# A change to a kernel

A Trainium2 kernel in Tile. Each change is traced through the code before it is run; then its result is given, and at the end why.

## The reference

~~~python
import jax, jax.numpy as jnp
from jax import lax
import numpy as np
D_MODEL = 1024
BATCH = 1
SEQ = 1024
DEPTH = 1
DEC_BATCH = 1
DEC_SEQ = 32
PAST_LEN = 1024
CHUNK = 64
GLA_HEADS = 4
GLA_DK = 128
GLA_DV = 256
GLA_KEY = GLA_HEADS * GLA_DK
GLA_VAL = GLA_HEADS * GLA_DV
GLA_RANK = 16
GLA_TAU = 16.0
CONV_DIM = D_MODEL
CONV_W = 3
D_FF = -(-8 * D_MODEL // (3 * 256)) * 256
N_MOD = 6
EPS = 1e-6
IN_SIZES = (GLA_KEY, GLA_KEY, GLA_VAL, GLA_VAL, GLA_RANK, CONV_DIM, CONV_DIM, CONV_DIM, D_MODEL, D_MODEL)
IN_DIM = sum(IN_SIZES)
kernel_name = 'streaming_gla_shortconv_hybrid'
def rmsnorm(x, g):
    xf = x.astype(jnp.float32)
    xf = xf * lax.rsqrt(jnp.mean(xf * xf, axis=-1, keepdims=True) + EPS)
    return (xf * g.astype(jnp.float32)).astype(x.dtype)
def gla_recurrence(q, k, v, la, S0):
    Bn, L = q.shape[0], q.shape[1]
    blk = min(CHUNK, L)
    n = L // blk
    def to_blocks(t):
        return jnp.moveaxis(t.reshape((Bn, n, blk) + t.shape[2:]), 1, 0)
    mask = jnp.tril(jnp.ones((blk, blk), bool))[None, :, :, None, None]
    def step(S, inp):
        qb, kb, vb, lb = inp
        bcum = jnp.cumsum(lb, axis=1)
        diff = bcum[:, :, None] - bcum[:, None]
        decay = jnp.exp(jnp.where(mask, diff, -jnp.inf))
        scores = jnp.einsum('bihd,bjhd,bijhd->bhij', qb, kb, decay)
        o = (jnp.einsum('bhij,bjhv->bihv', scores, vb)
             + jnp.einsum('bihd,bhdv->bihv', qb * jnp.exp(bcum), S))
        blast = bcum[:, -1]
        S = (jnp.exp(blast)[..., None] * S
             + jnp.einsum('bjhd,bjhv->bhdv', kb * jnp.exp(blast[:, None] - bcum), vb))
        return S, o
    S, o = lax.scan(step, S0, (to_blocks(q), to_blocks(k), to_blocks(v), to_blocks(la)))
    o = jnp.moveaxis(o, 0, 1).reshape(Bn, L, GLA_HEADS, GLA_DV)
    return S, o
def causal_conv(u, prev, conv_w, conv_b):
    L = u.shape[1]
    up = jnp.concatenate([prev.astype(u.dtype), u], axis=1)
    y = up[:, 0:L] * conv_w[0] + up[:, 1:L + 1] * conv_w[1] + up[:, 2:L + 2] * conv_w[2] + conv_b
    return y, up[:, L:]
def token_mixer(h, S0, conv_prev, w_in, w_alpha, b_alpha, gla_norm_g, w_gla_out, conv_w, conv_b, w_conv_out, w_o):
    Bn, L, _ = h.shape
    z = h @ w_in
    q, k, v, g, a, cb, cc, ch, ga, gb = jnp.split(z, list(np.cumsum(IN_SIZES)[:-1]), axis=-1)
    q = q.reshape(Bn, L, GLA_HEADS, GLA_DK).astype(jnp.float32) * (GLA_DK ** -0.5)
    k = k.reshape(Bn, L, GLA_HEADS, GLA_DK).astype(jnp.float32)
    v = v.reshape(Bn, L, GLA_HEADS, GLA_DV).astype(jnp.float32)
    la = jax.nn.log_sigmoid((a @ w_alpha + b_alpha).astype(jnp.float32)) / GLA_TAU
    la = la.reshape(Bn, L, GLA_HEADS, GLA_DK)
    S_new, o = gla_recurrence(q, k, v, la, S0.astype(jnp.float32))
    o = o * lax.rsqrt(jnp.mean(o * o, axis=-1, keepdims=True) + EPS) * gla_norm_g.astype(jnp.float32)
    o = o.reshape(Bn, L, GLA_VAL).astype(h.dtype) * jax.nn.silu(g)
    y_a = o @ w_gla_out
    conv, new_buf = causal_conv(cc * ch, conv_prev, conv_w, conv_b)
    y_b = (cb * conv) @ w_conv_out
    merged = jax.nn.sigmoid(ga) * y_a + jax.nn.sigmoid(gb) * y_b
    return merged @ w_o, S_new, new_buf
def layer(x, c, S0, conv_prev, p):
    (w_mod, b_mod, norm1_g, w_in, w_alpha, b_alpha, gla_norm_g, w_gla_out,
     conv_w, conv_b, w_conv_out, w_o, norm2_g, w_ffn_in, w_ffn_out) = p
    mod = (c @ w_mod + b_mod)[:, None, :]
    sh1, sc1, g1, sh2, sc2, g2 = jnp.split(mod, N_MOD, axis=-1)
    h = rmsnorm(x, norm1_g) * (1 + sc1) + sh1
    m, S_new, buf = token_mixer(h, S0, conv_prev, w_in, w_alpha, b_alpha, gla_norm_g, w_gla_out,
                                conv_w, conv_b, w_conv_out, w_o)
    x = x + g1 * m
    h = rmsnorm(x, norm2_g) * (1 + sc2) + sh2
    gt, upv = jnp.split(h @ w_ffn_in, 2, axis=-1)
    x = x + g2 * ((jax.nn.silu(gt) * upv) @ w_ffn_out)
    return x, S_new, buf
def setup_inputs(seed: int = 0) -> dict:
    key = jax.random.key(seed)
    ks = jax.random.split(key, 24)
    f32 = jnp.float32
    D = D_MODEL
    def nrm(k, shape, scale):
        return jax.random.normal(k, shape, f32) * scale
    return {
        'x_prompt': nrm(ks[0], (BATCH, SEQ, D), 1.0),
        'x_sample': nrm(ks[1], (DEC_BATCH, DEC_SEQ, D), 1.0),
        'c_prompt': nrm(ks[2], (BATCH, D), 1.0),
        'c_sample': nrm(ks[3], (DEC_BATCH, D), 1.0),
        'state_gla': nrm(ks[4], (DEPTH, DEC_BATCH, GLA_HEADS, GLA_DK, GLA_DV), 0.5),
        'cache_conv': nrm(ks[5], (DEPTH, DEC_BATCH, CONV_W - 1, CONV_DIM), 1.0),
        'w_mod': nrm(ks[6], (DEPTH, D, N_MOD * D), 0.5 * D ** -0.5),
        'b_mod': nrm(ks[7], (DEPTH, N_MOD * D), 0.02),
        'norm1_g': 1.0 + nrm(ks[8], (DEPTH, D), 0.02),
        'w_in': nrm(ks[9], (DEPTH, D, IN_DIM), D ** -0.5),
        'w_alpha': nrm(ks[10], (DEPTH, GLA_RANK, GLA_KEY), GLA_RANK ** -0.5),
        'b_alpha': nrm(ks[11], (DEPTH, GLA_KEY), 0.02),
        'gla_norm_g': 1.0 + nrm(ks[12], (DEPTH, GLA_DV), 0.02),
        'w_gla_out': nrm(ks[13], (DEPTH, GLA_VAL, D), GLA_VAL ** -0.5),
        'conv_w': nrm(ks[14], (DEPTH, CONV_W, CONV_DIM), CONV_W ** -0.5),
        'conv_b': nrm(ks[15], (DEPTH, CONV_DIM), 0.02),
        'w_conv_out': nrm(ks[16], (DEPTH, CONV_DIM, D), CONV_DIM ** -0.5),
        'w_o': nrm(ks[17], (DEPTH, D, D), D ** -0.5),
        'norm2_g': 1.0 + nrm(ks[18], (DEPTH, D), 0.02),
        'w_ffn_in': nrm(ks[19], (DEPTH, D, 2 * D_FF), D ** -0.5),
        'w_ffn_out': nrm(ks[20], (DEPTH, D_FF, D), D_FF ** -0.5),
        'norm_f_g': 1.0 + nrm(ks[21], (D,), 0.02),
    }
def reference(x_prompt, x_sample, c_prompt, c_sample, state_gla, cache_conv, w_mod, b_mod, norm1_g,
              w_in, w_alpha, b_alpha, gla_norm_g, w_gla_out, conv_w, conv_b, w_conv_out, w_o,
              norm2_g, w_ffn_in, w_ffn_out, norm_f_g):
    Bp = x_prompt.shape[0]
    yp, ys = x_prompt, x_sample
    sp_list, cp_list, ss_list, cs_list = [], [], [], []
    for l in range(DEPTH):
        p = (w_mod[l], b_mod[l], norm1_g[l], w_in[l], w_alpha[l], b_alpha[l], gla_norm_g[l],
             w_gla_out[l], conv_w[l], conv_b[l], w_conv_out[l], w_o[l], norm2_g[l],
             w_ffn_in[l], w_ffn_out[l])
        S0_p = jnp.zeros((Bp, GLA_HEADS, GLA_DK, GLA_DV), jnp.float32)
        buf0_p = jnp.zeros((Bp, CONV_W - 1, CONV_DIM), x_prompt.dtype)
        yp, sp, cp = layer(yp, c_prompt, S0_p, buf0_p, p)
        ys, ss, cs = layer(ys, c_sample, state_gla[l], cache_conv[l], p)
        sp_list.append(sp)
        cp_list.append(cp)
        ss_list.append(ss)
        cs_list.append(cs)
    y_prompt = rmsnorm(yp, norm_f_g)
    y_sample = rmsnorm(ys, norm_f_g)
    state_gla_p = jnp.stack(sp_list)
    cache_conv_p = jnp.stack(cp_list)
    state_gla_s = jnp.stack(ss_list)
    cache_conv_s = jnp.stack(cs_list)
    return (y_prompt, y_sample, state_gla_p, cache_conv_p, state_gla_s, cache_conv_s)
_drawn_inputs = setup_inputs
def setup_inputs(seed=0):
    import zlib
    import numpy as np
    out = dict(_drawn_inputs(seed))
    spreads = {}
    factors = {'b_alpha': 5.162, 'gla_norm_g': 8.0, 'conv_b': 8.0, 'norm2_g': 5.624, 'norm_f_g': 2.766}
    for name, (base, spread) in spreads.items():
        noise = np.random.default_rng([zlib.crc32(name.encode()), seed]).standard_normal(out[name].shape)
        drawn = base * np.exp(spread * noise) if base else spread * noise
        out[name] = __import__('jax').numpy.asarray(drawn.astype(out[name].dtype))
    for name, factor in factors.items():
        out[name] = (out[name] * factor).astype(out[name].dtype)
    return out
~~~

## The kernel

This version passes the check below. Parts that the changes do not touch are left out, as marked.

~~~python
from contextlib import ExitStack
import concourse.bass as bass
import concourse.tile as tile
from concourse import mybir
from concourse._compat import with_exitstack
F32 = mybir.dt.float32
F32R = mybir.dt.float32r
U8 = mybir.dt.uint8
AF = mybir.ActivationFunctionType
ALU = mybir.AluOpType
P = 128
D = 1024
KT = D // P
S = 1024
DS = 32
T = S + DS
NB = 3
BO = (0, 384, 768, T)
BW = 384
H = 4
DK = 128
DV = 256
RANK = 16
DFF = 2816
FT = DFF // P
EPS = 1e-6
QSCALE = DK ** -0.5
ITAU = 1.0 / 16.0
LEVELS = (64, 32, 16, 8, 4, 2, 1)
FC = 6
PARTS = (2, 2, 2, 2)
CW = 264
NCH = T // CW
NE = 7
NDT = 7
DVE_ADD = (5,)
KKB = 3
VSB = 1
EBB = 2
NRM = 5
DGL = 4
SSETS = 1
DTB = 1
ORDER2 = "p0 p1 p2 p3 p4 p5 p6 p7 s0 s1 w0 s2 s3 w1 s4 h0 h1 h2 s5 h3 s6 h4 s7 h5 h6 h7 c1".split()
W_LO = ('dve', 'pool')
W1_LO = ('pool', 'dve', 'pool', 'pool')
ORDER = "x0 w0 c0 m0 x1 c1 m1 x2 w1 x3 c2 m2 x4 w2 w3 g0 c4 c3 g1 x5 m3 m4 x6 x7 s0 s1 g2 g3 c5 m5 c7 c6 m6 g4 m7 g5 g6 g7".split()
Q0, K0, G0, CB0, CC0, CH0, GA0, GB0 = 0, 4, 8, 16, 24, 32, 40, 48
def blk(b):
    return slice(BO[b], BO[b + 1])
def wd(b):
    return BO[b + 1] - BO[b]
def ck(c):
    return slice(c * CW, (c + 1) * CW)
# ... lines 55 to 83 left out
):
    nc = tc.nc
    const = ctx.enter_context(tc.tile_pool(name="const", bufs=1))
    wp = ctx.enter_context(tc.tile_pool(name="wp", bufs=2))
    r1 = ctx.enter_context(tc.tile_pool(name="r1", bufs=16))
    psm = ctx.enter_context(tc.tile_pool(name="psm", bufs=4, space=bass.MemoryType.PSUM))
    psx = ctx.enter_context(tc.tile_pool(name="psx", bufs=4, space=bass.MemoryType.PSUM))
    dram = ctx.enter_context(tc.tile_pool(name="dram", bufs=1, space=bass.MemoryType.DRAM))
    def f(t):
        return t.bitcast(F32)
    q_d = dram.tile([P, H, T], F32, name="q_d")
    k_d = dram.tile([P, H, T], F32, name="k_d")
    b_d = dram.tile([P, H, T], F32, name="b_d")
    v_d = dram.tile([T, H * DV], F32, name="v_d")
    o_d = dram.tile([P, 2 * H, T], F32, name="o_d")
    c_d = [dram.tile([P, T], F32, name=f"c_d{j}") for j in range(KT)]
    mg_d = [dram.tile([P, T], F32, name=f"mg_d{j}") for j in range(KT)]
    sb_d = [dram.tile([P, T], F32, name=f"sb_d{j}") for j in range(KT)]
    ident = const.tile([P, P], F32, name="ident")
    ones = const.tile([P, P], F32, name="ones")
    masks = const.tile([P, 2 * len(LEVELS) + 1, P], U8, name="masks")
    epst = const.tile([P, 1], F32, name="epst")
    bmod = const.tile([P, 48], F32, name="bmod")
    ngs = const.tile([P, 3, KT], F32, name="ngs")
    glag = const.tile([P, 2], F32, name="glag")
    convp = const.tile([P, 4, KT], F32, name="convp")
    balpha = const.tile([P, H], F32, name="balpha")
    mods = const.tile([P, 2, 48], F32, name="mods")
    cco = const.tile([P, 2, KT, 2], F32, name="cco")
    nc.vector.memset(ones, 1.0)
    nc.vector.memset(epst, EPS)
    def mm(ps, lhsT, rhs, start, stop):
        nc.tensor.matmul(ps, lhsT, rhs, start=start, stop=stop)
    def split(raw, hi, lo, hi_eng="act", lo_eng="pool"):
        if hi_eng == "act":
            nc.scalar.copy(hi, raw)
        else:
            nc.vector.tensor_copy(hi, raw)
        if lo_eng == "pool":
            nc.gpsimd.tensor_tensor(lo, raw, f(hi), op=ALU.subtract)
        else:
            nc.vector.tensor_tensor(lo, raw, f(hi), op=ALU.subtract)
    uid = [0]
    def nm(s):
        uid[0] += 1
        return f"{s}_{uid[0]}"
    pin = [False]
    def load(dst, src):
        ins = nc.sync.dma_start(dst, src)
        if pin[0]:
            tc.keep_in_program_order(ins)
    def raw_half(n, w=P):
        return wp.tile([P, n, w], F32, tag="raw", name=nm("raw"), bufs=4)
    def load_w(ap, nk=KT, w=P, hi_eng="act", lo_eng="pool", hl=None):
        if hl is None:
            hi = wp.tile([P, nk, w], F32R, tag="whi", name=nm("whi"), bufs=3)
            lo = wp.tile([P, nk, w], F32R, tag="wlo", name=nm("wlo"), bufs=3)
        else:
            hi, lo = hl
        for k0, k1 in ((0, (nk + 1) // 2), ((nk + 1) // 2, nk)):
            raw = raw_half(k1 - k0, w)
            load(raw, ap[:, k0:k1, :])
            split(raw, hi[:, k0:k1, :], lo[:, k0:k1, :], hi_eng, lo_eng)
        return hi, lo
    def gemm_block(ps, w, act, b, ks):
        hi, lo = w
        n = len(ks)
        for i, k in enumerate(ks):
            ah, al = act[k]
            mm(ps[:, : wd(b)], hi[:, k, :], ah[:, blk(b)], i == 0, False)
            mm(ps[:, : wd(b)], hi[:, k, :], al[:, blk(b)], False, False)
            mm(ps[:, : wd(b)], lo[:, k, :], ah[:, blk(b)], False, i == n - 1)
    def gemm(w, act, evac, nk=KT, blocks=range(NB)):
        for b in blocks:
            ps = psm.tile([P, 512], F32, tag="m", name=nm("ps"))
            gemm_block(ps, w, act, b, list(range(nk)))
            evac(b, ps[:, : wd(b)])
    with tc.tile_pool(name="p1", bufs=1) as p1:
        SL = "s"
        NSL = 9
        cb = p1.tile([P, 2, D], F32, name="cb")
        b1 = const.tile([P, KT], F32, name="b1")
        am1 = const.tile([P, 2, KT], F32, name="am1")
        am2 = const.tile([P, 2, KT], F32, name="am2")
# ... lines 168 to 170 left out
        warm = p1.tile([P, 1], F32, name="warm")
        nc.scalar.activation(warm, epst, AF.Sqrt)
        nc.vector.tensor_scalar(b1, bmod[:, 8:16], 1.0, None, op0=ALU.add)
        def cond(s):
            if s:
                load(cb[:, s, :], c_row[:, s * D : (s + 1) * D].to_broadcast([P, D]))
                return
            crow = p1.tile([1, D], F32, tag="wm", name=nm("crow"), bufs=5)
            load(crow, c_row[:, s * D : (s + 1) * D])
            for i in range(2):
                ps = psm.tile([P, 512], F32, tag="m", name=nm("pscb"))
                mm(ps, ones[0:1, :], crow[:, i * 512 : (i + 1) * 512], True, True)
                nc.vector.tensor_copy(cb[:, s, i * 512 : (i + 1) * 512], ps)
        pin[0] = True
        cond(0)
        def mod_tile(j, s=None):
            wm = p1.tile([P, D], F32, tag="wm", name=nm("wm"), bufs=5)
            load(wm, w_modT[j])
            for st in (0, 1) if s is None else (s,):
                junk = p1.tile([P, D], F32, tag="junk", name=nm("junk"), bufs=1)
                nc.vector.tensor_tensor_reduce(
                    junk, wm, cb[:, st, :], 1.0, 0.0, ALU.mult, ALU.add, mods[:, st, j : j + 1]
                )
        def scale_col(k, s):
            mod_tile(8 + k, s)
            nc.vector.tensor_scalar(
                am1[:, s, k : k + 1], mods[:, s, 8 + k : 9 + k], b1[:, k : k + 1], ngs[:, 0, k : k + 1],
                op0=ALU.add, op1=ALU.mult,
            )
        def shift_col(k, s):
            mod_tile(k, s)
            nc.vector.tensor_tensor(mods[:, s, k : k + 1], mods[:, s, k : k + 1], bmod[:, k : k + 1], op=ALU.add)
        HW = BO[2]
        xs, sqs, xm, ws = [], [], [], []
        ssq0 = p1.tile([P, T], F32, tag="sq", name="ssq0", bufs=4)
        def load_x(k):
            x = p1.tile([P, T], F32, tag=SL, name=f"x{k}", bufs=NSL)
            load(x, xT[k])
            xs.append(x)
            if k == 0:
                nc.scalar.activation(ssq0, x, AF.Square)
                sqs.append(ssq0)
                return
            sq = p1.tile([P, T], F32, tag="sq", name=nm("sq"), bufs=4)
            nc.scalar.activation(sq, x, AF.Square)
            (nc.vector if k in DVE_ADD else nc.gpsimd).tensor_tensor(ssq0, ssq0, sq, op=ALU.add)
        def scaled(k):
            hi, lo = (r1.tile([P, HW], F32R, tag="r1", name=nm("xm")) for _ in range(2))
            nc.scalar.activation(hi, xs[k][:, :HW], AF.Copy, scale=am1[:, 0, k : k + 1])
            nc.vector.scalar_tensor_tensor(
                lo, xs[k][:, :HW], am1[:, 0, k : k + 1], f(hi), op0=ALU.mult, op1=ALU.subtract
            )
            xm.append((hi, lo))
        def kmajor(pss, w3, act, k):
            ah, al = act
            for (i, b), t in pss.items():
                hi, lo = w3[i]
                ps = t[:, : wd(b)]
                mm(ps, hi[:, k, :], ah[:, blk(b)], k == 0, False)
                mm(ps, hi[:, k, :], al[:, blk(b)], False, False)
                mm(ps, lo[:, k, :], ah[:, blk(b)], False, k == KT - 1)
        def banks(keys):
            return {(i, b): ((psm, psx)[b]).tile([P, 512], F32, tag="mx"[b], name=nm("psk")) for i, b in keys}
        msc = p1.tile([P, 9], F32, name="msc")
        nc.gpsimd.memset(msc, 1.0)
        rstds = []
        def sums():
            psq = psx.tile([P, 512], F32, tag="x", name="psq")
            for c in range(9):
                n = min(P, T - c * P)
                for i, sq in enumerate(sqs):
                    mm(psq[:n, c : c + 1], sq[:, c * P : c * P + n], ones[:, 0:1], i == 0, i == len(sqs) - 1)
            nc.scalar.activation(msc[:, 0:8], psq[:, 0:8], AF.Sqrt, bias=epst, scale=1.0 / D)
            nc.scalar.activation(msc[:DS, 8:9], psq[:DS, 8:9], AF.Sqrt, bias=epst[:DS], scale=1.0 / D)
            nc.vector.reciprocal(msc, msc)
        def spread():
            rstd = p1.tile([P, T], F32, tag="sq", name="rstd", bufs=4)
            rstds.append(rstd)
            for c0, c1 in ((0, 4), (4, 8), (8, 9)):
                psb = psx.tile([P, 512], F32, tag="x", name=nm("psb"))
                n = min(P, T - c0 * P)
                for c in range(c0, c1):
                    mm(psb[:, (c - c0) * P : (c - c0) * P + n], msc[:, c : c + 1].to_broadcast([P, P]), ident[:, :n], True, True)
                w = (c1 - c0 - 1) * P + n
                nc.scalar.copy(rstd[:, c0 * P : c0 * P + w], psb[:, :w])
        pss = banks(((0, 0), (0, 1), (1, 0), (1, 1), (2, 0), (2, 1), (3, 0)))
        for item in ORDER:
# ... lines 258 to 264 left out
            elif kind == "w":
                hl = [p1.tile([P, KT, P], F32R, name=nm("hl")) for _ in range(2)] if k == 3 else None
# ... lines 267 to 273 left out
        xsm = p1.tile([P, KT, DS], F32, name="xsm")
        hs = p1.tile([P, KT, 2, DS], F32R, name="hs")
        def modulate_sample(k):
            xr, (hi, lo) = xsm[:, k, :], h[k]
            bias, scale = mods[:, 1, k : k + 1], am1[:, 1, k : k + 1]
            nc.scalar.activation(hi[:, S:T], xr, AF.Identity, bias=bias, scale=scale)
            nc.scalar.activation(xr, xr, AF.Identity, bias=bias, scale=scale)
            nc.vector.tensor_tensor(lo[:, S:T], xr, f(hi[:, S:T]), op=ALU.subtract)
            nc.gpsimd.tensor_copy(hs[:, k, 0, :], f(hi[:, S:T]))
            nc.gpsimd.tensor_copy(hs[:, k, 1, :], f(lo[:, S:T]))
        stk = []
        for i in range(4):
            tag, bufs = ("sq", 4) if i < 3 else (SL, NSL)
            stk.append(p1.tile([P, T], F32, tag=tag, name=nm("st"), bufs=bufs))
# ... lines 288 to 290 left out
        for item in ORDER2:
# ... lines 292 to 300 left out
            else:
                hi, lo = (r1.tile([P, T + 2], F32R, tag="r1", name=nm("h")) for _ in range(2))
# ... lines 303 to 315 left out
        def evac_to(dst_d, hd, scale):
            st = p1.tile([P, T], F32, tag=SL, name=nm("st"), bufs=NSL)
            def ev(b, ps):
                nc.scalar.activation(st[:, blk(b)], ps, AF.Copy, scale=scale)
                if b == NB - 1:
                    nc.scalar.dma_start(dst_d[:, hd, :], st)
            return ev
        pss = banks(((0, 1), (1, 0), (1, 1), (2, 0), (2, 1)))
# ... lines 324 to 332 left out
        war = p1.tile([P, KT, RANK], F32, tag="wm", name="war", bufs=5)
        wa = p1.tile([P, KT, 6, RANK], F32R, name="wa")
# ... lines 335 to 339 left out
        alr = p1.tile([6 * RANK, H * DK], F32, tag="wm", name="alr", bufs=5)
        al = p1.tile([6 * RANK, H * DK], F32R, name="al")
# ... lines 342 to 353 left out
        A = p1.tile([6 * RANK, T], F32R, tag="sq", name="A", bufs=4)
        for b in range(NB):
# ... lines 356 to 358 left out
            ps = psm.tile([P, 512], F32, tag="m", name=nm("psa"))
# ... lines 360 to 369 left out
        for m0, m1 in ((0, 8), (8, 15)):
            mf = p1.tile([P, 8, P], F32, tag="wm", name=nm("mf"), bufs=5)
            nc.scalar.dma_start(mf[:, : m1 - m0, :], masks_in[:, m0:m1, :])
            nc.vector.tensor_copy(masks[:, m0:m1, :], mf[:, : m1 - m0, :])
        cm = p1.tile([P, T], F32, tag=SL, name="cm", bufs=NSL)
        nc.vector.memset(cm, 1.0)
        nc.vector.memset(cm[:, 0 : S + 1 : P], 0.0)
        def decay(hd):
            ta = p1.tile([P, T], F32, tag=SL, name=nm("ta"), bufs=NSL)
            tb = p1.tile([P, T], F32, tag=SL, name=nm("tb"), bufs=NSL)
            for b in range(NB):
                ps = psx.tile([P, 512], F32, tag="x", name=nm("psl"))
# ... lines 382 to 390 left out
            td = p1.tile([P, T], F32, tag=SL, name=nm("td"), bufs=NSL)
# ... lines 392 to 399 left out
        def some_mods(n):
            for _ in range(n):
                if later:
                    mod_tile(later.pop(0))
        def head_tail(i):
            hi, lo = load_w(w_in[K0 + i])
            st = stk[i]
            ps = psm.tile([P, 512], F32, tag="m", name=nm("ps"))
# ... lines 408 to 413 left out
            bc = p1.tile([P, 1], F32, tag="bc", name=nm("bc"), bufs=2)
# ... lines 415 to 419 left out
        def group_tail(i):
            gemm(load_w(w_in[Q0 + i]), h, evq[i], blocks=(2,))
        tails = [(group_tail, i) for i in range(2)] + [(head_tail, i) for i in range(4)]
        for hd in range(H):
            decay(hd)
            vw = []
            for half in range(2):
                hi = wp.tile([P, 4, DV], F32R, tag="whi", name=nm("vhi"), bufs=3)
                lo = wp.tile([P, 4, DV], F32R, tag="wlo", name=nm("vlo"), bufs=3)
# ... lines 429 to 433 left out
            for tt in range(9):
                n = P if tt < 8 else DS
                sl = slice(tt * P, tt * P + n)
                ps = psm.tile([P, 512], F32, tag="m", name=nm("psv"))
# ... lines 438 to 450 left out
                vst = p1.tile([P, DV], F32, tag="vst", name=nm("vst"), bufs=3)
# ... lines 452 to 470 left out
    with tc.tile_pool(name="gl", bufs=1) as gl:
        ones_r = gl.tile([P, P], F32R, name="ones_r")
        nc.vector.tensor_copy(ones_r, ones)
        def mview(mask_index, heads):
            return masks[:, mask_index : mask_index + 1, :].to_broadcast([P, heads, P])
        s_sb = []
        for i in range(SSETS):
            pr = []
            for ab in range(2):
                t = gl.tile([P, H, P], F32, name=f"s_sb{i}{ab}")
# ... lines 481 to 483 left out
        def gt(shape, tag, bufs, dt=F32):
            return gl.tile(shape, dt, tag=tag, name=nm(tag), bufs=bufs)
        def transpose_k(kk):
            pst = psx.tile([P, 512], F32, tag="x", name=nm("pst"))
            for hd in range(H):
                nc.tensor.transpose(pst[:, hd * P : (hd + 1) * P], kk[:, hd, :], ident)
            hi, lo = (gt([P, H, P], "kk", KKB, F32R) for _ in range(2))
            hf, lf = (t.rearrange("p h n -> p (h n)") for t in (hi, lo))
            nc.scalar.copy(hf, pst)
            nc.vector.tensor_tensor(lf, pst, f(hf), op=ALU.subtract)
            return hi, lo
        def split_v(v):
            hi, lo = gt([P, H * DV], "vhi", VSB, F32R), gt([P, H * DV], "vlo", VSB, F32R)
            split(v, hi, lo, "act", "pool")
            return hi, lo
        def state_update(old, decay, kt, v):
            new = gt([P, H, DV], "state", 1) if old is None else old
            (kh, kl), (vh, vl) = kt, v
            for hp in range(2):
                psn = psx.tile([P, 512], F32, tag="x", name=nm("psn"))
# ... lines 504 to 519 left out
        def norm_sq(psos, n):
            sq = [gt([P, 512], "nrm", NRM) for _ in range(2)]
            for hf in range(2):
                nc.scalar.activation(sq[hf][:, :n], psos[hf][:, :n], AF.Square)
            ms = sq[0][:, :n]
            nc.vector.tensor_tensor(ms, ms, sq[1][:, :n], op=ALU.add)
            hi, lo = (gt([P, 512], "nrm", NRM, F32R) for _ in range(2))
            nc.scalar.copy(hi[:, :n], ms)
            nc.gpsimd.tensor_tensor(lo[:, :n], ms, f(hi[:, :n]), op=ALU.subtract)
            return sq + [hi, lo]
        def norm_out(sq, psos, n, dsts):
            ms = sq[0][:, :n]
            pms = psx.tile([P, 512], F32, tag="x", name=nm("pms"))
# ... lines 533 to 552 left out
        def sample():
# ... lines 554 to 575 left out
                def v3(ap):
                    return ap.rearrange("p (n s) -> p n s", s=2 * m)
# ... lines 578 to 599 left out
            for w in (work[:3], work[3:]):
                yield 1
                for kk, qq, mi in w:
                    ps = psx.tile([P, 512], F32, tag="x", name=nm("pss"))
# ... lines 604 to 607 left out
            for hf in range(2):
                pso = psx.tile([P, 512], F32, tag="x", name=nm("psos"))
# ... lines 610 to 614 left out
            pst = psx.tile([P, 512], F32, tag="x", name=nm("psts"))
# ... lines 616 to 622 left out
            for hp in range(2):
                psn = psx.tile([P, 512], F32, tag="x", name=nm("psns"))
# ... lines 625 to 632 left out
        def load_pair(pr):
# ... lines 634 to 637 left out
            BB = gt([P, 2, H, P], "bb", 1)
# ... lines 639 to 656 left out
            def v3(ap):
                return ap.rearrange("p h (n s) -> p (h n) s", s=2 * m)
            def v4(ap):
                return ap.rearrange("p a h (n s) -> p (a h n) s", s=2 * m)
# ... lines 661 to 690 left out
        def prep_diag(pair, ab):
            Z0, Z1, _, _ = pair
            kk, qq = (Z0[:, 0], Z1[:, 1]) if ab == 0 else (Z1[:, 0], Z0[:, 1])
            prod = gt([P, 512], "nrm", NRM)
            hi, lo = (gt([P, 512], "nrm", NRM, F32R) for _ in range(2))
            nc.gpsimd.tensor_tensor(prod.rearrange("p (h n) -> p h n", h=H), kk, qq, op=ALU.mult)
            split(prod, hi, lo, "act", "pool")
            return hi, lo
        def out_chunk(v, sc, qs, state):
            psos = []
            for hf in range(2):
                pso = psx.tile([P, 512], F32, tag="x", name=nm("pso"))
                for hd in range(H):
                    po = pso[:, hd * P : (hd + 1) * P]
                    c0 = hd * DV + hf * P
                    mm(po, v[:, c0 : c0 + P], sc[:, hd, :], True, state is None)
                    if state is not None:
                        mm(po, state[:, hd, hf * P : (hf + 1) * P], qs[:, hd, :], False, True)
                psos.append(pso)
            return psos, norm_sq(psos, 512)
        def finish_chunk(psos, sq, t0):
            oT = gt([P, 2 * H, P], "oT", 1)
            norm_out(sq, psos, 512, [oT[:, hf : 2 * H : 2, :] for hf in range(2)])
            nc.scalar.dma_start(o_d[:, :, t0 : t0 + P], oT)
        def prompt():
# ... lines 716 to 719 left out
            for pr in range(npair):
                Z0, Z1, BB, vs = pair
                SS = s_sb[pr % SSETS]
                for li in range(len(LEVELS)):
# ... lines 724 to 727 left out
                    ps = psx.tile([P, 512], F32, tag="x", name=nm("pslv"))
# ... lines 729 to 737 left out
                for ab in range(2):
                    ps = psx.tile([P, 512], F32, tag="x", name=nm("psdg"))
# ... lines 740 to 757 left out
        UE = T + 4
        def csegs(b):
            out = []
            for lo in range(BO[b], BO[b + 1], P):
                hi = min(lo + P, BO[b + 1])
                def nat(t, o, lo=lo, hi=hi):
                    if lo >= S:
                        return t[:, lo + 2 + o : hi + 2 + o]
                    v = t[:, lo + o : hi + o]
                    return v[:, ::-1] if (lo // P) % 2 else v
                out.append((lo, hi, nat))
            return out
# ... lines 770 to 774 left out
                def ev_cc(b, ps, ccs=ccs):
                    nc.scalar.copy(ccs[:, blk(b)], ps)
                def ev_ch(b, ps, ccs=ccs, u=u):
                    for lo, hi, nat in csegs(b):
                        nc.vector.tensor_tensor(nat(u, 2), ps[:, lo - BO[b] : hi - BO[b]], ccs[:, lo:hi], op=ALU.mult)
# ... lines 780 to 793 left out
                def ev_cb(b, ps, acc=acc, j=j, ccs=ccs):
                    for lo, hi, nat in csegs(b):
                        nc.vector.tensor_tensor(ccs[:, lo:hi], ps[:, lo - BO[b] : hi - BO[b]], nat(acc, 0), op=ALU.mult)
                    if b == NB - 1:
                        nc.scalar.dma_start(c_d[j], ccs[:, :T])
                yield from gemm_steps(load_w(w_in[CB0 + j]), h, ev_cb)
        def gemm_steps(w, act, evac):
            for b in range(NB):
                gemm(w, act, evac, blocks=(b,))
                yield 1
        def gla():
            yield from sample()
            yield from prompt()
# ... lines 807 to 812 left out
    r2 = ctx.enter_context(tc.tile_pool(name="r2", bufs=1))
    def big(i):
        tag, bufs = ("a", 12) if i < 12 else ("x", 8)
        return r2.tile([P, T], F32R, tag=tag, name=nm("g"), bufs=bufs)
    cpair = []
    with tc.tile_pool(name="t3", bufs=1) as t3:
        def bt(b, tag, bufs=2):
            return t3.tile([P, BW], F32, tag=tag, name=nm(tag), bufs=bufs)[:, : wd(b)]
# ... lines 821 to 824 left out
            def ev_g(b, ps, j=j, hi=hi, lo=lo):
                o = bt(b, "o")
                nc.sync.dma_start(o, o_d[:, j, blk(b)])
                sg = bt(b, "t")
                nc.scalar.activation(sg, ps, AF.Silu)
                nc.vector.tensor_tensor(sg, sg, o, op=ALU.mult)
                split(sg, hi[:, blk(b)], lo[:, blk(b)], "act", "dve")
            gemm(load_w(w_in[G0 + j]), h, ev_g)
        for j in range(KT):
            wa, wb = load_w(w_in[GA0 + j]), load_w(w_gla_out[j])
            for b in range(NB):
                psa = psm.tile([P, 512], F32, tag="m", name=nm("ps"))
# ... lines 837 to 839 left out
                psb = psm.tile([P, 512], F32, tag="m", name=nm("ps"))
# ... lines 841 to 844 left out
            def ev_gb(b, ps, j=j):
                sb = bt(b, "sa")
                nc.scalar.activation(sb, ps, AF.Sigmoid)
                nc.scalar.dma_start(sb_d[j][:, blk(b)], sb)
# ... lines 849 to 855 left out
    t4 = ctx.enter_context(tc.tile_pool(name="t4", bufs=1, reuse_waits="tile"))
    def td(dt=F32):
        return t4.tile([P, 2 * CW], dt, tag="d", name=nm("d"), bufs=NDT)
    def te(dt=F32):
        return t4.tile([P, CW], dt, tag="e", name=nm("e"), bufs=NE)
    def gemm_cols(ps, w, act, ks):
        hi, lo = w
        n = len(ks)
        for i, k in enumerate(ks):
            ah, al = act(k)
            mm(ps, hi[:, k, :], ah, i == 0, False)
            mm(ps, hi[:, k, :], al, False, False)
            mm(ps, lo[:, k, :], ah, False, i == n - 1)
    def psc():
        return psm.tile([P, 512], F32, tag="m", name=nm("ps"))[:, :CW]
    mp = [
        [tuple(r1.tile([P, 4, CW], F32R, tag="r1", name=nm("mp")) for _ in range(2)) for _ in range(2)]
# ... lines 873 to 886 left out
    x1_d = [dram.tile([P, T], F32, name=f"x1_d{j}") for j in range(KT)]
    ssq = [None] * NCH
    ops = [[None] * 7 for _ in range(2)]
    WQ = (CW + 2, CW)
    def segments(c0, c1):
        return [(lo, hi, s) for lo, hi, s in ((c0, min(c1, S), 0), (max(c0, S), c1, 1)) if lo < hi]
    x1c = {}
    def out_proj(j, w, c, first):
        x1 = te()
        x1c[j, c] = x1
        nc.sync.dma_start(x1, xT[j][:, ck(c)])
        ps = psc()
# ... lines 899 to 905 left out
        if first:
            ssq[c] = te()
            nc.scalar.activation(ssq[c], x1, AF.Square)
        else:
            q2 = te()
            nc.scalar.activation(q2, x1, AF.Square)
            nc.gpsimd.tensor_tensor(ssq[c], ssq[c], q2, op=ALU.add)
    def inv_rms(ssqs, n, r):
        ps = psx.tile([P, 512], F32, tag="x", name=nm("pss"))
        for i, part in enumerate(ssqs):
            mm(ps[:, :n], ones, part, i == 0, i == len(ssqs) - 1)
        nc.scalar.activation(r, ps[:, :n], AF.Sqrt, bias=epst, scale=1.0 / D)
        nc.vector.reciprocal(r, r)
        return r
    B11, B21, B22, T4, T1, T2, T3 = range(7)
    def make_ops(q):
        n = 0
        for i in (B11, B21, T2, T3, T1, B22, T4):
            ops[q][i] = []
            for _ in range(2):
                sh = [P, 4, WQ[q]]
                if q == 0 and n < 12:
                    t = r2.tile(sh, F32R, tag="a", name=nm("op"), bufs=12)
                elif q == 0 or n < 6:
                    t = r2.tile(sh, F32R, tag="x", name=nm("op"), bufs=8)
                else:
                    t = r1.tile(sh, F32R, tag="r1", name=nm("op"))
                ops[q][i].append(t)
                n += 1
    def put(q, i, ks, cols, src, lo_eng=None):
        hi, lo = (t[:, ks, cols] for t in ops[q][i])
        nc.scalar.copy(hi, src)
        (lo_eng or nc.vector).tensor_tensor(lo, src, f(hi), op=ALU.subtract)
    def seven(q, ks, cols, b11, b12, b21, b22, t1, t2, t3_, t4_):
        put(q, B11, ks, cols, b11)
# ... lines 941 to 956 left out
    def raw_op(j, c):
        q, e, r, k = c // 2, c % 2, j // 4, j % 4
        if (q, r, k) not in raws:
            raws[q, r, k] = td()
        t = raws[q, r, k][:, e * CW : (e + 1) * CW]
        x1 = x1c.pop((j, c))
        for lo, hi, s in segments(c * CW, (c + 1) * CW):
            sl = slice(lo - c * CW, hi - c * CW)
            nc.vector.tensor_scalar(t[:, sl], x1[:, sl], am2[:, s, j : j + 1], None, op0=ALU.mult)
    def prep(q, k):
        ra, rb = raws.pop((q, 0, k)), raws.pop((q, 1, k))
        ta, tb = td(), td()
        yield from seven(
            q, k, slice(0, CW), ra[:, :CW], ra[:, CW:], rb[:, :CW], rb[:, CW:],
            ta[:, :CW], ta[:, CW:], tb[:, :CW], tb[:, CW:],
        )
    def prep_shift():
        t = td().rearrange("p (i k n) -> p i k n", i=8, n=2)[:, :, :4, :]
        def quarter(r, s):
            return sh2[s][:, 4 * r : 4 * r + 4].rearrange("p (k n) -> p k n", n=1).to_broadcast([P, 4, 2])
        b = [quarter(r, s) for r in range(2) for s in range(2)]
        yield from seven(0, slice(0, 4), slice(CW, CW + 2), *b, *(t[:, i] for i in range(4)))
    pend = []
    def some_prep(n):
        while pend and n > 0:
            if next(pend[0], 0) == 0:
                pend.pop(0)
            n -= 1
    def out_pass(q):
        cs = (2 * q, 2 * q + 1)
        for j in (0, 4, 1, 5, 2, 6, 3, 7):
            w = load_w(w_o[j])
            for c in cs:
                out_proj(j, w, c, j == 0)
                raw_op(j, c)
                some_prep(2)
            if j >= 4:
                pend.append(prep(q, j - 4))
# ... lines 995 to 997 left out
    rs = r1.tile([P, T], F32, tag="r1", name="rs")
# ... lines 999 to 1005 left out
    a_d = [dram.tile([P, T], F32, name=f"a_d{i}") for i in range(FT)]
    gran = [0]
    def granule(src, lo_eng):
        gran[0] += 1
        tag = ("whi", "wlo")[gran[0] % 2]
        t = wp.tile([P, KT, P], F32R, tag=tag, name=nm("wg"), bufs=3)
        hi, lo = t[:, :4, :], t[:, 4:, :]
        nc.scalar.copy(hi, src)
        lo_eng.tensor_tensor(lo, src, f(hi), op=ALU.subtract)
        return hi, lo
    def product(ps, w, b, first):
        (wh, wl), (bh, bl) = w, b
        for k in range(4):
            for i, (l, r) in enumerate(((wh, bh), (wh, bl), (wl, bh))):
                nc.tensor.matmul(
                    ps, l[:, k, :], r[:, k, :], start=first and k == 0 and i == 0,
                    stop=k == 3 and i == 2, skip_group_check=True,
                )
    def ffn_pair(fi):
# ... lines 1025 to 1029 left out
        X = [psm.tile([P, 512], F32, tag="m", name=nm("psX"))[:, :n] for n in WQ]
        V = [psx.tile([P, 512], F32, tag="x", name=nm("psV"))[:, :n] for n in WQ]
        W = [psx.tile([P, 512], F32, tag="x", name=nm("psW"))[:, :n] for n in WQ]
        C = slice(0, CW)
        bz = t4.tile([P, 7], F32, tag="bz", name=nm("bz"), bufs=3)
        au = r1.tile([P, T], F32, tag="r1", name=nm("au"))
# ... lines 1036 to 1038 left out
        def wsum(name, x, y, op):
            t = td()[:, : 4 * P].rearrange("p (k n) -> p k n", k=4)
            nc.vector.tensor_tensor(t, x, y, op=op)
            sums[name] = t
            return t
        def hold(dst, q, i):
            nc.scalar.copy(dst, X[q][:, C])
            if q == 0:
                nc.vector.tensor_copy(bz[:, i : i + 1], X[q][:, CW : CW + 1])
        def times_r(dst, src, c):
            nc.vector.tensor_tensor(dst, src, rs[:, ck(c)], op=ALU.mult)
        def bias(c, up):
            return [(slice(lo - c * CW, hi - c * CW), bz[:, 2 * up + s : 2 * up + s + 1])
                    for lo, hi, s in segments(c * CW, (c + 1) * CW)]
        def silu(t, c):
            for sl, bc in bias(c, 0):
                nc.scalar.activation(t[:, sl], t[:, sl], AF.Silu, bias=bc)
        def gate(t, g, c):
            for sl, bc in bias(c, 1):
                nc.vector.scalar_tensor_tensor(t[:, sl], t[:, sl], bc, g[:, sl], op0=ALU.add, op1=ALU.mult)
        def add_to(t, ps, q, i, j):
            nc.vector.tensor_tensor(t, ps[:, C], t, op=ALU.add)
            if q == 0:
                nc.vector.tensor_tensor(bz[:, i : i + 1], ps[:, CW : CW + 1], bz[:, j : j + 1], op=ALU.add)
        def first(q):
            p1[q] = te()
            hold(p1[q], q, 4)
        def second(q):
            add_to(p1[q], W[q], q, 0, 4)
            times_r(p1[q], p1[q], 2 * q)
            silu(p1[q], 2 * q)
        def third(q):
            hold(a[q][:, C], q, 5)
        def fifth(q):
            hold(a[q][:, CW:], q, 6)
            add_to(a[q][:, CW:], V[q], q, 3, 6)
            times_r(a[q][:, CW:], a[q][:, CW:], 2 * q + 1)
        def sixth(q):
            g2[q] = te()
            if q == 0:
                nc.vector.tensor_copy(bz[:, 1:2], X[q][:, CW : CW + 1])
            times_r(g2[q], X[q][:, C], 2 * q + 1)
            silu(g2[q], 2 * q + 1)
        def seventh(q):
            add_to(a[q][:, C], V[q], q, 2, 5)
            times_r(a[q][:, C], a[q][:, C], 2 * q)
            gate(a[q][:, C], p1[q], 2 * q)
            gate(a[q][:, CW:], g2[q], 2 * q + 1)
            if fi < FC:
                nc.scalar.dma_start(a_d[fi][:, 2 * q * CW : 2 * (q + 1) * CW], a[q])
        steps = [
            (lambda: x11, nc.vector, X, B11, True, first),
            (lambda: x12, nc.gpsimd, W, B21, True, second),
            (lambda: wsum("s2", wsum("s1", x21, x22, ALU.add), x11, ALU.subtract), nc.vector, X, T2, False, third),
            (lambda: wsum("s3", x11, x21, ALU.subtract), nc.vector, V, T3, True, None),
            (lambda: sums["s1"], nc.vector, X, T1, False, fifth),
            (lambda: wsum("s4", x12, sums["s2"], ALU.subtract), nc.vector, X, B22, False, sixth),
            (lambda: x22, nc.gpsimd, V, T4, False, seventh),
        ]
        def run(step, w, q):
            _, _, dst, i, start, after = step
            product(dst[q], w, ops[q][i], start)
            if after is not None:
                after(q)
            if q:
                some_prep(1)
        ahead = 6 if fi == 0 else 0
        ws = [granule(st[0](), st[1]) for st in steps[:ahead]]
        for q in range(2):
# ... lines 1108 to 1115 left out
    op_d = [dram.tile([P, 7, 2, 2 * CW], F32, name=f"op_d{i}") for i in range(NP2)]
    ORDER7 = (B11, B21, T2, T3, T1, B22, T4)
    def prep2(i, a1, a2):
# ... lines 1119 to 1121 left out
        def put2(n, src):
            t = r1.tile([P, 2, 2, CW], F32R, tag="r1", name=nm("st"))
            nc.scalar.copy(t[:, 0], src)
            nc.vector.tensor_tensor(t[:, 1], src, f(t[:, 0]), op=ALU.subtract)
            nc.scalar.dma_start(op_d[i][:, n], f(t).rearrange("p h q n -> p h (q n)"))
        def sub(x, y):
            t = td().rearrange("p (q n) -> p q n", q=2)
            nc.gpsimd.tensor_tensor(t, x, y, op=ALU.subtract)
            return t
        for _ in range(4):
# ... lines 1132 to 1152 left out
    for fi in range(FT):
        au = ffn_pair(fi)
        if fi >= FC:
            if held_a is None:
                held_a = au
            else:
                pend.append(prep2((fi - FC) // 2, held_a, au))
                held_a = None
    def unit(tag, shape, dt=F32R):
        if tag == "r1":
            return r1.tile(shape, dt, tag="r1", name=nm("a"))
        return r2.tile(shape, dt, tag="a", name=nm("a"), bufs=12)
    ap = []
    cw = {j: load_w(w_ffn_out[j, :, :FC, :], nk=FC) for j in range(2)}
    for i in range(FC):
        raw = unit("a", [P, T], F32)
        nc.sync.dma_start(raw, a_d[i])
        hi, lo = unit("a", [P, T]), unit("r1", [P, T])
        split(raw, hi, lo, "act", "dve" if i % 2 else "pool")
        ap.append((hi, lo))
    def axpy(j, c0, n, ps):
        for lo, hi, s in segments(c0, c0 + n):
            xv = x1[j][:, lo:hi]
            nc.vector.scalar_tensor_tensor(
                xv, ps[:, lo - c0 : hi - c0], g2c[s][:, j : j + 1], xv, op0=ALU.mult, op1=ALU.add
            )
    TAGS = ("r1", "a") * 6 + ("r1", "r1")
    def load_ops(p0, n, res):
        i = 0
        for o in ORDER7:
            for k in range(n):
                t = unit(TAGS[i], [P, 2, 2 * CW])
                load(f(t), op_d[p0 + k][:, o])
                res[o][k] = t
                i += 1
                yield 1
    def some_loads(n):
        while loads and n > 0:
            if next(loads[0], 0) == 0:
                loads.pop(0)
            n -= 1
    def out_raws(j, f0, n):
        x = []
        for jj in (j, j + 4):
            raw = raw_half(2 * n)
            load(raw, w_ffn_out[jj, :, f0 : f0 + 2 * n, :])
            x += [raw.rearrange("p (k e) c -> p k e c", e=2)[:, :, e, :] for e in range(2)]
        return x
    x1 = [None] * KT
    def load_x1(j):
        x1[j] = r2.tile([P, T], F32, tag="x", name=nm("x1"), bufs=8)
        load(x1[j], x1_d[j])
    pin[0] = True
    load_x1(0)
    opers = [[[None] * n for _ in range(7)] for n in PARTS]
# ... lines 1208 to 1214 left out
        gemm(cw.pop(j), ap, lambda b, ps, j=j: axpy(j, BO[b], wd(b), ps), nk=FC)
        if j > 1:
            some_prep(3)
    def out_granules(x, n, place):
        x11, x12, x21, x22 = x
        def wsum(a, b, op):
            t = td()[:, : n * P].rearrange("p (k c) -> p k c", k=n)
            nc.vector.tensor_tensor(t, a, b, op=op)
            return t
        def gr(src):
            t = place(n)
            hi, lo = t[:, 0], t[:, 1]
            nc.scalar.copy(hi, src)
            nc.gpsimd.tensor_tensor(lo, src, f(hi), op=ALU.subtract)
            return hi, lo
        yield B11, gr(x11)
        yield B21, gr(x12)
        s1 = wsum(x21, x22, ALU.add)
        s2 = wsum(s1, x11, ALU.subtract)
        yield T2, gr(s2)
# ... lines 1235 to 1238 left out
    def wplace(n):
        gran[0] += 1
        t = wp.tile([P, KT, P], F32R, tag=("whi", "wlo")[gran[0] % 2], name=nm("wg"), bufs=3)
        return t[:, : 2 * n, :].rearrange("p (h k) c -> p h k c", h=2)
    def product2(ps, w, o, q, n, first):
        c = slice(q * CW, (q + 1) * CW)
        for k in range(n):
            for i, (l, r) in enumerate(((0, 0), (0, 1), (1, 0))):
                nc.tensor.matmul(
                    ps, w[l][:, k, :], o[k][:, r, c], start=first and k == 0 and i == 0,
                    stop=k == n - 1 and i == 2, skip_group_check=True,
                )
    PLAN = {
        B11: (0, True, (0, 0)), B21: (2, True, (0, 0)), T2: (0, False, (4, 0)), T3: (1, True, (4, 1)),
        T1: (0, False, (4, 1)), B22: (0, False, (0, 1)), T4: (1, False, (4, 0)),
    }
    def out_pairs(jqs, grs, o, n):
        ps = [
            (
                psm.tile([P, 512], F32, tag="m", name=nm("psX"))[:, :CW],
                psx.tile([P, 512], F32, tag="x", name=nm("psV"))[:, :CW],
                psx.tile([P, 512], F32, tag="x", name=nm("psW"))[:, :CW],
# ... lines 1261 to 1263 left out
        for gs in zip(*grs):
            for (j, q), banks_, (i, g) in zip(jqs, ps, gs):
# ... lines 1266 to 1268 left out
                some_prep(1)
    ssq2 = [None] * 2
    ssq_last = []
    def sq_acc(j, q, apart):
        q2 = td()
        nc.scalar.activation(q2, x1[j][:, 2 * q * CW : 2 * (q + 1) * CW], AF.Square)
        if apart:
            ssq_last.append(q2)
        elif ssq2[q] is None:
            ssq2[q] = q2
        else:
            nc.gpsimd.tensor_tensor(ssq2[q], ssq2[q], q2, op=ALU.add)
    def finish(q):
        n = 2 * CW
        c = slice(q * n, (q + 1) * n)
        r = td()
        for e in range(2):
            ps = psx.tile([P, 512], F32, tag="x", name=nm("pss"))[:, :CW]
            parts = [ssq2[q]] + ssq_last
            for i, t in enumerate(parts):
                mm(ps, ones, t[:, e * CW : (e + 1) * CW], i == 0, i == len(parts) - 1)
            nc.scalar.activation(r[:, e * CW : (e + 1) * CW], ps, AF.Sqrt, bias=epst, scale=1.0 / D)
            yield 1
        m = n if q else CW // 2
        for i in range(0, n, m):
            nc.vector.reciprocal(r[:, i : i + m], r[:, i : i + m])
            yield 1
        for g in ((0, 4), (1, 5), (2, 6), (3, 7)):
            yt = r1.tile([P, T], F32, tag="r1", name=nm("yt"))
            for i, j in enumerate(g):
                xv, yv = x1[j][:, c], yt[:, i * n : (i + 1) * n]
                eng = nc.gpsimd if not q or j in (4, 6, 7) else nc.vector
                eng.tensor_tensor(yv, xv, r, op=ALU.mult)
                nc.sync.dma_start(y_out[j, :, c], yv)
                yield 1
    turns = [(p, j) for p in range(len(PARTS)) for j in range(4)]
    raws_of = {}
    def ahead(i):
        if i < len(turns):
            p, j = turns[i]
            raws_of[p, j] = out_raws(j, FC + 2 * sum(PARTS[:p]), PARTS[p])
# ... lines 1310 to 1313 left out
    for part, n in enumerate(PARTS):
        last = part == len(PARTS) - 1
        o = opers[part]
        if not last:
            loads.append(load_ops(p0 + n, PARTS[part + 1], opers[part + 1]))
            for j in range(4):
# ... lines 1320 to 1323 left out
        else:
            slots = []
            def place(n):
                if not slots:
                    t = unit(TAGS[place.n % 14], [P, 2, 2, n, P])
                    place.n += 1
                    slots.extend([t[:, 1], t[:, 0]])
                return slots.pop()
            place.n = 0
            kept = [[] for _ in range(4)]
            def keep(j):
                for g in out_granules(raws_of[part, j], n, place):
                    kept[j].append(g)
                    yield g
            for q in range(2):
                for j in (0, 2):
                    g = kept[j : j + 2] if q else [keep(j), keep(j + 1)]
                    out_pairs(((j, q), (j + 1, q)), g, o, n)
                    if q == 0:
                        for e in (2, 3):
                            ahead(4 * part + j + e)
                    for jj in (j, j + 4, j + 1, j + 5):
                        sq_acc(jj, q, q == 1 and j == 2)
                        xv = x1[jj][:, 2 * q * CW : 2 * (q + 1) * CW]
                        nc.scalar.activation(xv, xv, AF.Copy, scale=ngs[:, 2, jj : jj + 1])
# ... lines 1349 to 1351 left out
def kernel(**inputs):
# ... lines 1353 to 1356 left out
    def c(a):
        return np.ascontiguousarray(a)
    def pack(w):
        k, n = w.shape
        return c(w.reshape(k // P, P, n // P, P).transpose(2, 1, 0, 3))
    def cols(v):
        return c(v.reshape(-1, P).T)
# ... lines 1364 to 1371 left out
    pos = np.arange(P)
    masks = np.zeros((P, 2 * len(LEVELS) + 1, P), np.float32)
    for li, m in enumerate(LEVELS):
        same = (pos[:, None] // (2 * m)) == (pos[None, :] // (2 * m))
        left = (pos // m) % 2 == 0
# ... lines 1377 to 1379 left out
    arrays = {
# ... lines 1381 to 1388 left out
        "w_alpha": c(np.tile(g["w_alpha"][0], (6, 1))),
# ... lines 1390 to 1400 left out
        "w_ffn_out": pack(g["w_ffn_out"][0]),
        "ident": np.eye(P, dtype=np.float32),
        "masks": masks,
    }
    outs = {"y": (KT, P, T), "sp": (H, DK, DV), "ss": (H, DK, DV), "cc": (P, 2 * KT * 2)}
    nc = _bacc.Bacc("TRN2", target_bir_lowering=False, num_devices=1)
    args = [
        nc.dram_tensor("in_" + n, t.shape, mybir.dt.from_np(t.dtype), kind="ExternalInput").ap()
        for n, t in arrays.items()
    ]
    args += [nc.dram_tensor("out_" + n, s, F32, kind="ExternalOutput").ap() for n, s in outs.items()]
    with tile.TileContext(nc, schedule_with_timeline_sim=True) as tc:
        hybrid_trunk(tc, *args)
    r = run_bass_kernel_spmd(nc, [{"in_" + n: t for n, t in arrays.items()}], core_ids=[0]).results[0]
# ... lines 1415 to 1425 left out
~~~

## The check

Each version is built for the chip and then run in the instruction-level simulator with its race detector on. The run must end, and the outputs must be finite and agree with the reference within bounds. A version can fail by a data race, a semaphore race, a deadlock, NaN or inf, wrong values, a read of memory that it has not written, or a refusal by the build. The simulator fills memory that was never written with NaN and refuses most reads of bytes that still belong to an earlier tile. Tile gives a tile its slot at its first write; tiles of one tag take their slots in the order in which the code first writes them, while other ready work may be reordered; a deadlock over slots is found when the kernel is built. The race detector takes semaphore waits and drains, with what follows from them, as order. Queue order serves between TensorE's matmuls and transposes, except in the row-tile case below; on another engine it does not order a compute instruction's write after an earlier compute instruction's read, whatever the distance. It also counts as data races, when nothing orders them, two engines on one PSUM bank and 32-partition quadrant, reads included; two matmuls from different row tiles of one tiling mode into one bank and quadrant; and two Pool instructions in which different Q7 cores both read or both write the same 16 partitions, the cores being counted from each operand's start partition. A wait on an engine's compute instruction covers its earlier compute instructions. Most reads of SBUF or PSUM bytes last written under another tensor's name are refused, padding included.

## Change 1, to the kernel above

~~~diff
--- before.py
+++ after.py
@@ -1271,35 +1271,48 @@
     ssq_last = []
     def sq_acc(j, q, apart):
         q2 = td()
-        nc.scalar.activation(q2, x1[j][:, 2 * q * CW : 2 * (q + 1) * CW], AF.Square)
+        for c in ((1, 0) if apart else (2,)):
+            dst, src = q2, x1[j][:, 2 * q * CW : 2 * (q + 1) * CW]
+            if c < 2:
+                dst, src = (t[:, c * CW : (c + 1) * CW] for t in (dst, src))
+            nc.scalar.activation(dst, src, AF.Square)
         if apart:
             ssq_last.append(q2)
         elif ssq2[q] is None:
             ssq2[q] = q2
         else:
-            nc.gpsimd.tensor_tensor(ssq2[q], ssq2[q], q2, op=ALU.add)
+            (nc.vector if q else nc.gpsimd).tensor_tensor(ssq2[q], ssq2[q], q2, op=ALU.add)
+    BY_POOL = (0, 1, 5)
     def finish(q):
         n = 2 * CW
         c = slice(q * n, (q + 1) * n)
         r = td()
+        ps = psx.tile([P, 512], F32, tag="x", name=nm("pss"))
+        parts = [ssq2[q]] + ssq_last
+        for c6 in (3, 4, 5, 0, 1, 2):
+            for i, t in enumerate(parts):
+                mm(ps[:88, c6 : c6 + 1], t[:, c6 * 88 : (c6 + 1) * 88], ones[:, 0:1], i == 0, i == len(parts) - 1)
+        yield 1
+        rc = t4.tile([P, 6], F32, tag="rc", name=nm("rc"), bufs=2)[:88]
+        nc.scalar.activation(rc, ps[:88, :6], AF.Sqrt, bias=epst[:88], scale=1.0 / D)
+        nc.vector.reciprocal(rc, rc)
+        yield 1
         for e in range(2):
-            ps = psx.tile([P, 512], F32, tag="x", name=nm("pss"))[:, :CW]
-            parts = [ssq2[q]] + ssq_last
-            for i, t in enumerate(parts):
-                mm(ps, ones, t[:, e * CW : (e + 1) * CW], i == 0, i == len(parts) - 1)
-            nc.scalar.activation(r[:, e * CW : (e + 1) * CW], ps, AF.Sqrt, bias=epst, scale=1.0 / D)
-            yield 1
-        m = n if q else CW // 2
-        for i in range(0, n, m):
-            nc.vector.reciprocal(r[:, i : i + m], r[:, i : i + m])
+            ps = psx.tile([P, 512], F32, tag="x", name=nm("psb"))
+            for c6 in range(3 * e, 3 * e + 3):
+                at = (c6 - 3 * e) * 88
+                mm(ps[:, at : at + 88], rc[:, c6 : c6 + 1].to_broadcast([88, P]), ident[:88, :88], True, True)
+            nc.scalar.copy(r[:, e * CW : (e + 1) * CW], ps[:, :CW])
             yield 1
         for g in ((0, 4), (1, 5), (2, 6), (3, 7)):
             yt = r1.tile([P, T], F32, tag="r1", name=nm("yt"))
             for i, j in enumerate(g):
                 xv, yv = x1[j][:, c], yt[:, i * n : (i + 1) * n]
-                eng = nc.gpsimd if not q or j in (4, 6, 7) else nc.vector
-                eng.tensor_tensor(yv, xv, r, op=ALU.mult)
-                nc.sync.dma_start(y_out[j, :, c], yv)
+                if not q or j in BY_POOL:
+                    nc.gpsimd.tensor_tensor(yv, xv, r, op=ALU.mult)
+                else:
+                    nc.vector.scalar_tensor_tensor(yv, xv, ngs[:, 2, j : j + 1], r, op0=ALU.mult, op1=ALU.mult)
+                (nc.scalar if q and j in BY_POOL else nc.sync).dma_start(y_out[j, :, c], yv)
                 yield 1
     turns = [(p, j) for p in range(len(PARTS)) for j in range(4)]
     raws_of = {}
@@ -1342,10 +1355,11 @@
                     if q == 0:
                         for e in (2, 3):
                             ahead(4 * part + j + e)
-                    for jj in (j, j + 4, j + 1, j + 5):
-                        sq_acc(jj, q, q == 1 and j == 2)
-                        xv = x1[jj][:, 2 * q * CW : 2 * (q + 1) * CW]
-                        nc.scalar.activation(xv, xv, AF.Copy, scale=ngs[:, 2, jj : jj + 1])
+                    for jj in (j, j + 1, j + 4, j + 5):
+                        sq_acc(jj, q, q == 1 and jj > 5)
+                        if not q or jj in BY_POOL:
+                            xv = x1[jj][:, 2 * q * CW : 2 * (q + 1) * CW]
+                            nc.scalar.activation(xv, xv, AF.Copy, scale=ngs[:, 2, jj : jj + 1])
                 pend.append(finish(q))
             some_prep(99)
         p0 += n
~~~

### Trace

1. Hunks in order.
 - `sq_acc`: for `apart`, the Square is issued as two 264-column halves, the upper one first. The q=1 accumulation moves from Pool to VectorE. Tag "d".
 - `finish`: six sums `ps[:88, c6]` in one psx bank; a new tile `rc` [P,6] (t4, tag "rc", 2 bufs); two psx tiles `psb` that spread the result; `r` is written by ACT copies. The full-width reciprocal goes away.
 - `finish`, output: for q=1, j outside (0,1,5) uses `scalar_tensor_tensor` with `ngs[:, 2, j]`; for q=1 with j in BY_POOL the store goes out on ACT.
 - Last loop: jj order becomes j, j+1, j+4, j+5; `apart` becomes `jj > 5`; the in-place gain is conditional.

2. `sq_acc` by hand. `apart` false: c is 2 only, so `dst, src` stay 528 wide. `apart` true: c=1 takes columns 264:528, then c=0 takes 0:264. The pair is reset at the top of each trip, and the generator is unpacked at once, so no slice of a slice arises. Both halves of q2 are written.

3. Is each column block squared exactly once?
 - q=0, j=0: jj 0,1,4,5; j=2: jj 2,3,6,7. The first sets `ssq2[0]` and seven adds follow.
 - q=1: jj=0 sets `ssq2[1]`; 1,4,5,2,3 are added; 6 and 7 go to `ssq_last`. Total 1+5+2 = 8 blocks.

4. Could finish(0) pick up `ssq_last`, which belongs to q=1? `parts = [ssq2[q]] + ssq_last` is evaluated at the generator's first `next`. finish(0) is appended after the q=0 loop, and `some_prep(1)` in the q=1, j=0 `out_pairs` advances it. Appends to `ssq_last` come only after the q=1, j=2 `out_pairs`. The generator has 1+1+2+8 = 12 yields, against 7 granules × 2 pairs of calls there. Parts of `out_pairs` are left out, but the printed call sits inside the loops, and the list is empty at that time.

5. Shapes of the sums. lhsT `t[:, c6*88:(c6+1)*88]` is [128,88], rhs `ones[:, 0:1]` is [128,1], out [88,1]. Six times 88 is 528, so all columns are covered. c6=3..5 reads columns 264:528, which matches the half squared first; Tile gives the waits.

6. Six accumulation groups share one bank. For q=1, c6=3 runs start, middle, stop over three parts, and then c6=4 starts and clears the bits of that bank's quadrants. The Trainium skill's PSUM page says a second `first_mm` harms only a group still open. Could c6=4's start overtake c6=3's last matmul while the jj=7 square is late? Two TensorE instructions on one bank of one tensor are held in queue order by Tile's bank tracker, and `out_chunk` has the same form: four two-matmul groups in one bank. Matmuls also start and complete in program order. Each group is therefore closed before the next start, and cleared bits leave its data alone.

7. `rc`: `activation(rc, ps[:88, :6], AF.Sqrt, bias=epst[:88], scale=1.0 / D)` writes all of [88,6], the reciprocal runs in place, and then the matmuls read it. Rows 88..127 of `rc` are never written; does anything read them? The lhsT is `rc[:, c6:c6+1].to_broadcast([88, P])` and the rhs `ident[:88, :88]`: K=88, no row beyond 87. In PSUM only `ps[:88, :6]` is read, all written by the six groups.

8. Spread: out[m,n] = sum over k of rc[k,c6]·ident[k,n] = rc[n,c6]. Offsets `at` are 0, 88, 176, filling 264 columns; `ps[:, :CW]` is exactly that. Copies fill r 0:264 and 264:528. Each spread group is one matmul with start and stop, so the later starts spoil nothing. All operands are F32, as in `spread()`. Every new matmul begins at partition 0, so no second row tile enters.

9. psx slots. `out_pairs` uses two V and two W, four tiles of tag "x" with four slots, and finish adds pss, psb0, psb1 among them. PLAN first writes W at B21 and V at T3. With finish(0): pss at the first `some_prep`, then around W0, W1 come psb0 and psb1. pss is freed by the Sqrt, psb0 by an ACT copy; neither needs V or W to be evacuated. pss's own slot comes from the previous pass's evacuations, issued earlier. The exact evacuations are left out; the printed lines show no cycle.

10. Tag "d", seven slots. At finish(1): `ssq2[1]`, two apart tiles and r make four live; the old version kept four apart tiles and so six. finish(0)'s r is first written at the psb copy, after the final use of its inputs began; it is released by the eight products, which finish inside j=0's calls. ssq2[0] frees after the sums. No cycle appears.

11. Space for `rc`: 24 bytes pads to 32, times two = 64 per partition. Added up: wp 6×4096+4×2048 = 32768; r1 16×4256 = 68096; r2 20×4256 = 85120; t4 7×2112+7×1056+96 = 22272; printed const tiles about 4128. Sum 212384, plus 64 = 212448, against about 208 KiB. Room of about 400 bytes remains; const tiles on left-out lines (`sh2`, `g2c` may be views or small tiles) are unseen, so a small risk stays.

12. Gain. q=0: all eight j are scaled in place after their square, then multiplied by r on Pool. q=1: 0,1,5 are scaled in place, the other five receive `ngs[:, 2, j:j+1]` inside `scalar_tensor_tensor`. Is any column scaled twice or never? The two tests use the same condition, `not q or jj in BY_POOL`, so exactly once. The operands xv, r and the scalar all begin at partition 0 in SBUF, so no quadrant mismatch arises.

13. Moved engines. The VectorE add into `ssq2[1]` reads ACT output; Tile supplies that wait and the WAR waits for q2's slot. ACT's in-place gain follows the Square on the same x1 bytes, a tracked WAR as before. `nc.scalar.dma_start` of a yt half waits for the Pool product; the destinations `y_out[j, :, c]` are disjoint, so two queues do not meet.

14. Weighing: arithmetic, coverage and written bytes all come out right. The riskiest access is the multi-part accumulation of six columns in one bank, closed by queue order between TensorE instructions; next is the 64 bytes of `rc`, closed by the sum of step 11 apart from unseen tiles. The forecast is a pass.

Verdict before the run: it passes the check (chance of passing: 86 in 100).

### Result

The version passed the check.

## Why change 1 passed

A near version gave wrong values:

~~~text
output 0 (1, 1024, 1024): relative error 2.837e-01 (under 2e-2 is asked for); farthest at (0, 954, 554): 42.202728271484375 for 27.967376708984375
output 1 (1, 32, 1024): relative error 5.690e-06 (under 2e-2 is asked for); farthest at (0, 30, 13): 5.1378936767578125 for 5.137727737426758
output 2 (1, 1, 4, 128, 256): relative error 2.853e-06 (under 2e-2 is asked for); farthest at (0, 0, 3, 116, 167): 31.7015380859375 for 31.70170783996582
output 3 (1, 1, 2, 1024): relative error 8.666e-07 (under 2e-2 is asked for); farthest at (0, 0, 0, 826): -14.270354270935059 for -14.270366668701172
[cut]
~~~

From that version to this one (the hunks that bear on the fault; 4 others are left out):

~~~diff
--- before.py
+++ after.py
@@ -1285,10 +1290,7 @@
         ps = psx.tile([P, 512], F32, tag="x", name=nm("pss"))
         parts = [ssq2[q]] + ssq_last
-        for i, t in enumerate(parts):
-            for c6 in range(6):
-                nc.tensor.matmul(
-                    ps[:88, c6 : c6 + 1], t[:, c6 * 88 : (c6 + 1) * 88], ones[:, 0:1], start=i == 0,
-                    stop=i == len(parts) - 1, skip_group_check=True,
-                )
+        for c6 in (3, 4, 5, 0, 1, 2):
+            for i, t in enumerate(parts):
+                mm(ps[:88, c6 : c6 + 1], t[:, c6 * 88 : (c6 + 1) * 88], ones[:, 0:1], i == 0, i == len(parts) - 1)
         yield 1
         rc = t4.tile([P, 6], F32, tag="rc", name=nm("rc"), bufs=2)[:88]
~~~

The weak place is `ps` in `finish`: six sums, each over several `parts`, are accumulated in one PSUM bank. By the Trainium skill's PSUM page, a start matmul clears the written-bits of the whole 2 KiB bank in the quadrants it writes. A group still open there then has its next matmul overwrite instead of add.

`for c6 in (3, 4, 5, 0, 1, 2):` now stands outside `for i, t in enumerate(parts):`, so each column's group ends before the next start, and cleared bits leave its data alone.

The near version had the loops the other way round, with `start=i == 0`. For q=1 each start on columns 0 to 4 had its written-bits cleared by the next column's start, so the second part overwrote them and `ssq2[1]` was lost; column 5, the last to start, kept all its parts. The message fits. Position 954 lies in 128-column block 7, and `csegs` shows odd blocks stored reversed, so it sits in column 965, offset 437 of the second half; `c6` is 4, and its value is too large (42.20 for 27.97), as a mean square that lacks a part gives. The sample rows, offsets 496 to 527, fall in column 5, and output 1 is good to 5.690e-06. For q=0 `parts` has one entry, so nothing could be lost.

On a chip. No chip run of this version is shown, and a pass in the simulator leaves that open.

The trace in hindsight. The forecast was right. Step 6 decided it: it asked whether six groups in one bank harm each other and closed that by each group ending before the next start, which is the point that separates the two versions. The recounts hold: 8 blocks squared per half, 12 yields, six columns of 88 making 528, and 212448 bytes against about 208 KiB. Steps 4 and 9 rested partly on left-out lines of `out_pairs`, and step 11 on unseen const tiles; the pass settles those doubts for the build and the simulator. No second fault was named.

To carry over. When several accumulation groups share a PSUM bank and quadrant, check that the loop over a group's terms is the inner one, so that each group ends before another group's start clears the bits; test it with more than one term per group.
